# Multi-mixer attention blocks with gated feed-forward, using split float32 matmuls

A Trainium2 kernel in Tile, and a series of changes to it. Each change is traced through the code, then its result is given.

The kernel runs several attention mixers (`dilated`, `neighbours`, `mla`, `diff`, `swa`) and a gated feed-forward over 512 latent tokens, with 256 context tokens in the later layers. Each float32 operand of a projection is split into a high and a low part, and `mm3` adds three PE products into one PSUM tile. `attend` software-pipelines the units of a head: it emits the scores of one unit, then the rest of the preceding unit's `values`, and `fill` spreads the next head's projections and the gate projections between them. Tiles come from tagged rings (`hl` pages, `p` probabilities, `st` scratch, PSUM tags `mm`, `t`, `pv`, `s`), and a tile takes its slot at its first write. Waits between engines follow from which instruction writes and which reads the same bytes of a tile.

## The inputs

The reference program's inputs, by name, type and shape:

~~~text
x: float32 [1, 512, 1024]
c: float32 [1, 1024]
w_ada: float32 [1, 1024, 6144]
b_ada: float32 [1, 6144]
g_mix: float32 [1, 1024]
w_in: float32 [1, 1024, 5120]
rel_bias: float32 [32, 8]
na_rpb: float32 [1, 8, 15, 31]
w_branch_dil: float32 [1, 512, 1024]
w_branch_na: float32 [1, 512, 1024]
w_out: float32 [1, 1024, 1024]
g_ffn: float32 [1, 1024]
w_up: float32 [1, 1024, 5632]
conv_w: float32 [1, 3, 5632]
conv_b: float32 [1, 5632]
w_down: float32 [1, 2816, 1024]
g_final: float32 [1024]
c_2: float32 [1, 1024]
ctx_2: float32 [1, 256, 1024]
c_ctx_2: float32 [1024]
w_mod_2: float32 [2, 1024, 3072]
b_mod_2: float32 [2, 3072]
norm_g_2: float32 [2, 1024]
w_in_2: float32 [2, 1024, 11424]
mla_q_norm_2: float32 [2, 384]
mla_w_uq_2: float32 [2, 384, 768]
mla_kv_norm_2: float32 [2, 256]
mla_w_ukv_2: float32 [2, 256, 1536]
diff_lq1_2: float32 [2, 64]
diff_lk1_2: float32 [2, 64]
diff_lq2_2: float32 [2, 64]
diff_lk2_2: float32 [2, 64]
diff_subln_2: float32 [2, 128]
swa_sink_2: float32 [2, 16]
w_branch_2: float32 [2, 3, 1024, 1024]
w_out_2: float32 [2, 1024, 1024]
final_norm_2: float32 [1024]
~~~

## The kernel

This version passes the check below. Parts that the changes do not touch are left out, as marked.

~~~python
import math
from contextlib import ExitStack
import numpy as np
import concourse.bass as bass
import concourse.tile as tile
from concourse import mybir
F32 = mybir.dt.float32
F32R = mybir.dt.float32r
I32 = mybir.dt.int32
AF = mybir.ActivationFunctionType
ALU = mybir.AluOpType
AX = mybir.AxisListType
PSUM = bass.MemoryType.PSUM
DRAM = bass.MemoryType.DRAM
P = 128
D = 1024
S = 512
C = 256
KD = D // P
FF = 2816
NFF = FF // P
HALVES = ((0, 256), (256, 256))
EPS = 1e-6
NEG = -1e30
BIG = 3e38
# ... lines 26 to 29 left out
def _r(a, b):
    return np.arange(a, b)
def _units():
    u = []
    def add(name, width, fn):
        u.append((name, width, fn))
# ... lines 36 to 64 left out
    for l in range(2):
# ... lines 66 to 78 left out
        for g in range(4):
            def uq(i, l=l, g=g):
                w = i["mla_w_uq_2"][l]
                b0, b1 = 192 * g, 192 * g + 96
# ... lines 83 to 112 left out
def _swa_heads(j):
    return 8 * (j // 4) + j % 4, 8 * (j // 4) + 4 + j % 4
# ... lines 115 to 132 left out
def _consts():
# ... lines 134 to 141 left out
    c["lnc"] = np.tile(np.where(mult > 0, np.log(np.maximum(mult, 1)), NEG).astype(np.float32)[None], (8, 1))
# ... lines 143 to 221 left out
        nc.scalar.activation(hi[:, :n], raw[:, :n], AF.Copy)
        p.lo.tensor_tensor(lo[:, :n], raw[:, :n], hi[:, :n].bitcast(F32), op=ALU.subtract)
        return hi, lo
class Prog:
    def __init__(self, tc, A, out, stage=None):
        self.tc, self.nc, self.A, self.out, self.stage = tc, tc.nc, A, out, stage
        self.n = 0
        off, self.U = 0, {}
        for name, w, _ in _units():
            self.U[name] = (off, w)
            off += w * P
        self.lay, self.nvec = _vec_layout()
        self.bg, self.ahead, self.late = [], {}, []
        self.wide, self.turn = False, 0
        self.cur = None
        self.banks = dict(mm=3, t=1, pv=1, s=3)
        self.lo = self.nc.vector
        self.spare = 0
    def t(self, pool, shape, dt, tag, bufs=1):
        self.n += 1
        return pool.tile(shape, dt, tag=tag, name=f"{tag}_{self.n}", bufs=bufs)
    def ps(self, tag):
        if tag == "mm" and self.wide:
            self.turn += 1
            tag = ("mm", "s")[self.turn % 2]
        return self.t(self.pp, [P, 512], F32, tag, self.banks[tag])
    def page(self):
        return self.t(self.hlp, [P, 2, self.T], F32R, "hl", self.nhl)
    def f3(self):
        return self.t(self.fp, [P, self.T], F32, "f3", self.nf3)
    def p_(self):
        return self.t(self.fp, [P, self.T], F32, "p", self.np_)
    def st(self):
        return self.t(self.fp, [P, S], F32, "st", self.nst)
    def v(self, name, j=0, n=1):
        o, _ = self.lay[name]
        return self.vec[:, o + j:o + j + n]
    def w(self, name):
        return self.ahead.pop(name, None) or Weight(self, name)
    def load_ahead(self, names):
        for name in names:
            self.ahead[name] = Weight(self, name)
            self.ahead[name].cols(0, P)
    def mm3(self, ps, wh, wl, xh, xl, first, last):
        mm = self.nc.tensor.matmul
        mm(ps, wh, xh, start=first, stop=False)
        mm(ps, wl, xh, start=False, stop=False)
        mm(ps, wh, xl, start=False, stop=last)
    def proj(self, name, x, evac, kn=KD, m=P, ctx=False, k0=0, off=0, back=False, ranges=None):
        wt = self.w(name) if isinstance(name, str) else name
        for c0, n in ranges or ((0, S), (S, C))[:2 if ctx else 1][::-1 if back else 1]:
            ps = self.ps("mm")[:m, :n]
            cs = slice(c0, c0 + n)
            for k in range(kn):
                wh, wl = wt.cols(off + k * m, m)
                xh, xl = x[k0 + k] if isinstance(x[k0 + k], tuple) else (x[k0 + k][:, 0], x[k0 + k][:, 1])
                self.mm3(ps, wh, wl, xh[:, cs], xl[:, cs], k == 0, k == kn - 1)
                if k < kn - 1:
                    yield 3 * n * 0.424
            evac(ps, cs)
            yield 3 * n * 0.424
    def v_natural(self, name, x, evac, pairs, kn=KD):
        wt = self.w(name)
        for tks in pairs:
# ... lines 286 to 299 left out
            yield 3 * 109
    def split(self, dst_h, dst_l, src, scale=None):
        nc = self.nc
        if scale is None:
            nc.scalar.activation(dst_h, src, AF.Copy)
            nc.vector.tensor_tensor(dst_l, src, dst_h.bitcast(F32), op=ALU.subtract)
        else:
            nc.scalar.activation(dst_h, src, AF.Copy, scale=scale)
            nc.vector.scalar_tensor_tensor(dst_l, src, scale, dst_h.bitcast(F32), op0=ALU.mult, op1=ALU.subtract)
    def split_page(self, pg, src, cs, rows=slice(0, P), scale=None):
        self.split(pg[rows, 0, cs], pg[rows, 1, cs], src, scale)
    def run_all(self, gens):
        for g in gens:
            for _ in g:
                pass
    def run_pairs(self, gens, n=2):
        for i in range(0, len(gens), n):
            pair = gens[i:i + n]
            while pair:
                for g in list(pair):
                    if next(g, None) is None:
                        pair.remove(g)
    def fill(self, ns, *queues):
        while ns > 0:
            if self.cur is None:
                q = next((q for q in queues if q and (not isinstance(q[0], tuple) or q[0][0]())), None)
                if q is None:
                    return
                g = q.pop(0)
                self.cur = g[1] if isinstance(g, tuple) else g
            try:
                ns -= next(self.cur)
            except StopIteration:
                self.cur = None
    def attend(self, heads, opt, opt_ns):
        nu = sum(len(h[2]) for h in heads)
        pend = None
        for i, (_, _, units) in enumerate(heads):
            mand = heads[i + 1][0]() if i + 1 < len(heads) else []
            mns = heads[i + 1][1] if i + 1 < len(heads) else 0
            for s_, v_ in units:
                vals = pend() if pend else iter(())
                next(vals, None)
                s_()
                left = mns / len(units) + opt_ns / nu
                ns = left * 0.5
                self.fill(ns, mand, opt)
                for _ in vals:
                    left -= ns
                    self.fill(min(ns, left), mand, opt)
                pend = v_
                self.step_late()
                self.fill(left - ns, mand, opt)
                self.tick(1)
                self.step_late()
            self.finish(mand)
        for _ in pend():
            self.fill(2000, opt)
        while self.late:
            self.step_late()
            self.fill(2000, opt)
    def step_late(self):
        self.late = [g for g in self.late if next(g, 0) is None]
    def finish(self, queue):
        while queue:
            self.fill(1, queue)
        self.fill(1e9)
    def silu_row(self, name):
        nc = self.nc
        src = self.t(self.mp, [P, D], F32, "srow" + name)
        nc.sync.dma_start(src, bass.AP(tensor=self.A[name].tensor, offset=0, ap=[[0, P], [1, D]]))
        th = self.t(self.mp, [P, D], F32, "mraw", self.nraw)
        nc.scalar.activation(th, src, AF.Tanh, scale=0.5)
        nc.vector.scalar_tensor_tensor(src, th, 1.0, src, op0=ALU.add, op1=ALU.mult)
        return src
    def modvec(self, key, row, svecs, bias, outs, post=None, raws=None, pin=False):
        nc = self.nc
        def load(j):
# ... lines 378 to 383 left out
        for j in range(KD):
            while len(ready) < (2 if pin else 1) and j + len(ready) < KD:
                ready.append(load(j + len(ready)))
            raw = ready.pop(0)
            b = bias[:, j:j + 1]
            for i, (sv, out) in enumerate(zip(svecs, outs)):
                last = i == len(outs) - 1
                junk = raw if last else self.t(self.mp, [P, D], F32, "mt")
# ... lines 392 to 398 left out
    def tick(self, n=1):
        while n and self.bg:
            if next(self.bg[0], 0) == 0:
                self.bg.pop(0)
            else:
                n -= 1
    def drain(self):
        while self.bg:
            self.tick()
# ... lines 408 to 420 left out
    def gain(self, sc, g, o=slice(0, 8), g0=0):
        self.nc.vector.scalar_tensor_tensor(sc[:, o], sc[:, o], 1.0, self.v(g, g0, 8)[:, o], op0=ALU.add, op1=ALU.mult)
    def sumsq(self, acc, x, tmp, scale=1.0, eng=None):
        nc = self.nc
        sq = tmp()[:, :x.shape[-1]]
# ... lines 426 to 430 left out
    def sumsqs(self, xs, tmp):
# ... lines 432 to 434 left out
        return acc
    def tok_sum(self, acc, tag="t"):
        n = acc.shape[-1]
        ps = self.ps(tag)
        for t in range(n // P):
            self.nc.tensor.matmul(ps[:, t:t + 1], acc[:, t * P:t * P + P], self.ones[:, 0:1], start=True, stop=True)
        return ps[:, :n // P]
    def rstd(self, src, dim, src2=None, eps=None):
        nc = self.nc
        n = src.shape[-1]
        rt = self.t(self.sp, [P, 24], F32, "rstd", 3)
        v, r, q = rt[:, 0:n], rt[:, 8:8 + n], rt[:, 16:16 + n]
        if eps is None:
            nc.vector.tensor_scalar(out=v, in0=src, scalar1=1.0 / dim, scalar2=EPS, op0=ALU.mult, op1=ALU.add)
        else:
            nc.vector.scalar_tensor_tensor(v, src, 1.0 / dim, eps, op0=ALU.mult, op1=ALU.add)
        if src2 is not None:
            nc.vector.tensor_scalar(out=v, in0=v, scalar1=EPS, scalar2=None, op0=ALU.mult)
            nc.vector.scalar_tensor_tensor(v, src2, 1.0 / dim, v, op0=ALU.mult, op1=ALU.add)
        nc.vector.tensor_scalar(out=r.bitcast(I32), in0=v.bitcast(I32), scalar1=-0.5, scalar2=float(0x5f3759df),
                                op0=ALU.mult, op1=ALU.add)
        for _ in range(3):
            nc.vector.scalar_tensor_tensor(q, r, -0.5, v, op0=ALU.mult, op1=ALU.mult)
            nc.vector.tensor_tensor(q, q, r, op=ALU.mult)
            nc.vector.scalar_tensor_tensor(r, q, 1.5, r, op0=ALU.add, op1=ALU.mult)
        return r
    def bcast(self, r, tag="s"):
        n = r.shape[-1]
        ps = self.ps(tag)
        for t in range(n):
            self.nc.tensor.matmul(ps[:, t * P:t * P + P], r[:, t:t + 1].to_broadcast([P, P]), self.ident,
                                  start=True, stop=True)
        return ps[:, :n * P]
    def norm_tail(self, gens, xs, acc, ranges, tmp):
        rbs, r = [], None
        for i, (c0, n) in enumerate(ranges):
# ... lines 471 to 486 left out
    def small(self):
        return self.t(self.sp, [P, 16], F32, "m", 8)
    def scale_rows(self, p, r):
        if self.eng_norm == "act":
            self.nc.scalar.activation(p, p, AF.Copy, scale=r)
        else:
            self.nc.vector.tensor_scalar(out=p, in0=p, scalar1=r, scalar2=None, op0=ALU.mult)
    def biased_softmax(self, s, bias, n):
        nc = self.nc
        p = self.p_()[:, :n]
# ... lines 497 to 502 left out
        return p
    def values(self, pv, pp, chunks, stat):
        mm = self.nc.tensor.matmul
        grps, used = [], 513
        for c in chunks:
            w = P * len(c[0])
            if used + w > 512:
                grps.append([])
                used = 0
            grps[-1].append((used, w) + tuple(c))
            used += w
        parts = []
        def turn(grp):
            tp = self.ps("t")
            for o, _, ts, cols, _ in grp:
                for i, t in enumerate(ts):
                    self.nc.tensor.transpose(tp[:, o + i * P:o + i * P + P], pp[t][:, cols[i]:cols[i] + P], self.ident)
            n = grp[-1][0] + grp[-1][1]
            ph = self.t(self.vp, [P, 512], F32R, "pth", self.npt)
            pl = self.t(self.vp, [P, 512], F32R, "ptl", self.npt)
            self.split(ph[:, :n], pl[:, :n], tp[:, :n])
            parts.append((ph, pl))
        for grp in grps[:2]:
            turn(grp)
        yield
        for i, grp in enumerate(grps):
            ph, pl = parts[i]
            for x_, wide in ((ph, True), (pl, False)):
                for o, w, ts, _, key in grp:
                    dst = pv[:, ts[0] * P:ts[0] * P + w]
                    first = i == 0 and o == 0 and wide
                    last = i == len(grps) - 1 and o == grp[-1][0] and not wide
                    for sv in stat(key)[:2 if wide else 1]:
                        mm(dst, sv, x_[:, o:o + w], start=first, stop=last)
                        first = False
            if i + 2 < len(grps):
                turn(grps[i + 2])
            if i < len(grps) - 1:
                yield
    def fold_pair(self, pv, par, y, view=lambda a: a):
        nc = self.nc
        keep, move = (slice(0, 64), slice(64, P)) if par == 0 else (slice(64, P), slice(0, 64))
# ... lines 545 to 553 left out
    def vtile(self, i):
        return self.t(self.xp, [P, S], F32, f"x{i % KD}").bitcast(F32R)
    def dilated(self, h, line, opt, opt_ns):
        nc = self.nc
        ys, st = [], {}
        def prep(hd):
            if hd % 2:
                return []
            g = hd // 2
            q, k, lo = [self.page() for _ in range(3)]
            st["q", g], st["k", g] = q, (k, lo)
            ys.append(self.f3())
            def ev_q(ps, cs):
                self.put_q(q, ps[:, ::-1], cs, 0.125)
            def ev_k(ps, cs):
                self.split(k[:, 0], lo[:, 0], ps)
                self.stack_k((k, lo), S)
            gens = [self.proj(f"qd{g}", h, ev_q), self.proj(f"kd{g}", h, ev_k)]
            if g % 2 == 0:
                v = [self.vtile(2 * g + tk) for tk in range(4)]
                st["v", g] = st["v", g + 1] = v
                def ev(tks, ps):
                    for i, tk in enumerate(tks):
                        self.v_pairs(v[tk], ps[:, i * 256:i * 256 + 256])
                gens.append(self.v_natural(f"vd{g // 2}", h, ev, ((0, 1), (2, 3))))
            return gens
# ... lines 580 to 593 left out
            def values():
                if qp == 0:
                    st["pv"] = self.ps("pv")
                v = st["v", g]
                o = hd % 4 * 128
                yield from self.values(st["pv"][:, 256 * qp:256 * qp + 256], pp, [((0, 1), (c * P, c * P), c) for c in range(4)],
                            lambda c: (v[c][:, o:o + 128],))
                if qp:
                    self.fold_pair(st["pv"][:, ::-1], par, ys[g])
# ... lines 603 to 613 left out
        return ys
    def neighbours(self, h, opt, opt_ns):
        nc = self.nc
        ys, st = [], {}
# ... lines 618 to 621 left out
        def prep(hd):
            if hd % 2:
                return []
            g = hd // 2
            q, k, lo = [self.page() for _ in range(3)]
            st["q", g], st["k", g] = q, (k, lo)
            ys.append(self.f3())
            va = [self.vtile(2 * g + c) for c in range(2)]
            st["v", g] = va
            if g % 2 == 0:
                e = st["e", g // 2] = self.t(self.vp, [P, 1536], F32, "nae")
                nc.sync.dma_start(e, self.A["rpb"][g // 2])
            def ev_q(ps, cs):
                qt = self.st()
                nc.scalar.activation(own(qt), fwd(ps), AF.Copy)
                self.put_q(q, qt, cs, 0.125)
            def ev_k(ps, cs):
                self.split(own(k[:, 0]), own(lo[:, 0]), fwd(ps))
                self.stack_k((k, lo), S)
            def ev_v(ps, cs):
                vt = self.st()
                nc.scalar.activation(own(vt), fwd(ps), AF.Copy)
                for c in range(2):
                    tp = self.ps("t")
                    for i in range(2):
                        nc.tensor.transpose(tp[:, i * P:i * P + P], vt[:, (2 * c + i) * P:(2 * c + i) * P + P], self.ident)
                    self.v_pairs(va[c], tp[:, :256])
            return [self.proj(f"qn{g}", h, ev_q),
                    self.proj(f"kn{g}", h, ev_k),
                    self.proj(f"vn{g}", h, ev_v)]
# ... lines 652 to 672 left out
            def values():
                if qp == 0:
                    st["pv"] = self.ps("pv")
                va = st["v", g]
                both = [c for c in range(4) if all(a <= c < b for a, b in rng)]
                ch = [((0, 1), [(c - a) * P for a, _ in rng], c) for c in both]
                ch += [((i,), ((c - rng[i][0]) * P,), c) for i in range(2) for c in range(*rng[i]) if c not in both]
                yield from self.values(st["pv"][:, 256 * qp:256 * qp + 256], pp, ch, lambda c: (
                    va[c // 2][:, (c % 2) * 256 + par * 128:(c % 2) * 256 + par * 128 + 128],))
                if qp:
                    keep, move = (slice(0, 64), slice(64, P)) if par == 0 else (slice(64, P), slice(0, 64))
                    y, pv = fwd(ys[g]), own(st["pv"])
                    nc.scalar.activation(y[keep], pv[move], AF.Copy)
                    nc.vector.tensor_tensor(y[keep], pv[keep], y[keep], op=ALU.add)
# ... lines 687 to 693 left out
    def mixer1(self):
# ... lines 695 to 698 left out
        with ExitStack() as es:
            pool = lambda name, **kw: es.enter_context(tc.tile_pool(name=name, bufs=1, **kw))
# ... lines 701 to 762 left out
            def gate(j, b):
                def ev(ps, cs):
                    th = self.st()
                    nc.scalar.activation(th, ps, AF.Tanh, scale=0.5)
                    nc.sync.dma_start(tg[j][b], th)
# ... lines 768 to 781 left out
            for j in range(KD):
                wt = self.w(f"br{j}")
                tt, gens = [], []
                for b in range(2):
                    t_ = self.p_()
                    nc.sync.dma_start(t_, tg[j][b])
                    def ev(ps, cs, t_=t_):
                        nc.vector.scalar_tensor_tensor(t_, t_, 1.0, ps, op0=ALU.add, op1=ALU.mult)
                    gens.append(self.proj(wt, y, ev, kn=4, k0=4 * b, off=512 * b))
# ... lines 791 to 798 left out
            for j in range(KD):
                def ev(ps, cs, j=j):
                    nc.vector.scalar_tensor_tensor(x[j][:, cs], ps, ada[2][:, j:j + 1], x[j][:, cs],
                                                   op0=ALU.mult, op1=ALU.add)
                    nc.sync.dma_start(xq[j][:, cs], x[j][:, cs])
# ... lines 804 to 810 left out
    def ffn(self, x, xq, rbs, h, xd, x_close):
# ... lines 812 to 814 left out
        with ExitStack() as es:
            pool = lambda name, **kw: es.enter_context(tc.tile_pool(name=name, bufs=1, **kw))
# ... lines 817 to 827 left out
            self.mp = es.enter_context(tc.tile_pool(name="mp2", bufs=1, side="right"))
# ... lines 829 to 833 left out
            self.wide = True
            def by_halves(nm, ev):
                wt, ps = self.w(nm), self.ps("mm")
                for i, (c0, n_) in enumerate(HALVES):
# ... lines 838 to 844 left out
            def up_proj(nm, cj):
                u = tmp()
                def ev(ps, cs):
                    nc.scalar.activation(u, ps, AF.Identity, bias=cv[:, 132 + cj:133 + cj], scale=cv[:, 44 + cj:45 + cj])
                    nc.vector.scalar_tensor_tensor(u[:, 1:], ps[:, :S - 1], cv[:, cj:cj + 1], u[:, 1:],
                                                   op0=ALU.mult, op1=ALU.add)
                    nc.vector.scalar_tensor_tensor(u[:, :S - 1], ps[:, 1:], cv[:, 88 + cj:89 + cj], u[:, :S - 1],
                                                   op0=ALU.mult, op1=ALU.add)
# ... lines 853 to 891 left out
            for j in range(KD):
                x = h[j][:, 1, :S].bitcast(F32)
                def down(j=j, x=x):
                    xo = xos[j] = tmp()
                    nc.sync.dma_start(xo, xq[j])
                    def ev(ps, cs):
                        nc.vector.scalar_tensor_tensor(xo, ps, ada[5][:, j:j + 1], xo, op0=ALU.mult, op1=ALU.add)
                        nc.sync.dma_start(xd[j], xo)
                        nc.sync.dma_start(x, xo)
# ... lines 901 to 929 left out
            nc.vector.tensor_copy(self.rx, self.rstd(t1, D))
    def v_wide(self, name, x, pgs, kn):
        def ev(tks, ps):
            if tks[1] - tks[0] == 1:
                c = tks[0] % 3 * 256
                self.split_page(pgs[tks[0] // 3], ps, slice(c, c + 512))
            else:
                for i in range(2):
                    self.split_page(pgs[i], ps[:, i * 256:i * 256 + 256], slice(512, 768))
        return self.v_natural(name, x, ev, ((0, 1), (3, 4), (2, 5)), kn)
    def stat_wide(self, pgs, hc):
# ... lines 941 to 943 left out
        return stat
    def put_q(self, pg, src, cs, scale):
        nc = self.nc
        for r, o, c in ((slice(0, 64), slice(64, P), 0), (slice(64, P), slice(0, 64), 1)):
# ... lines 948 to 1001 left out
    def gates(self, l, r, h, ctx, ys, done):
        nc = self.nc
        tg = [self.t(self.dp, [P, S + C], F32, f"tg{l}{r}{j}") for j in range(KD)]
        def gm(j):
            def ev(ps, cs):
                th = self.st()[:, :ps.shape[-1]]
                nc.scalar.activation(th, ps, AF.Tanh, scale=0.5)
                nc.sync.dma_start(tg[j][:, cs], th)
            return self.proj(f"gm{l}{r}_{j}", h, ev, ctx=ctx)
        def zz(j):
            def ev(ps, cs):
                th = self.st()[:, :ps.shape[-1]]
                nc.scalar.activation(th, ps, AF.Tanh, scale=0.5)
                nc.vector.scalar_tensor_tensor(th, th, 1.0, ps, op0=ALU.add, op1=ALU.mult)
                nc.gpsimd.tensor_tensor(ys[j][:, cs], ys[j][:, cs], th, op=ALU.mult)
            return (lambda: j in done), self.proj(f"z{l}{r}_{j}", h, ev, ctx=ctx)
        return [gm(j) for j in range(KD)] + [zz(j) for j in range(KD)], tg
    def merge(self, l, r, ys, tg, ctx, acc):
        nc = self.nc
        n = S + C if ctx else S
        yp = []
        for j, y in enumerate(ys):
            if j % 2 == 0:
                pg = self.page()
            yr = (self.f3() if j else self.p_()).bitcast(F32R)
            self.split(pg[:, j % 2, :n], yr[:, :n], y[:, :n])
            yp.append((pg[:, j % 2], yr))
        sums = []
        for j in range(KD):
            t_ = self.p_()
            nc.sync.dma_start(t_[:, :n], tg[j][:, :n])
            if r:
                old = self.p_()
                nc.sync.dma_start(old[:, :n], acc[j][:, :n])
            def ev(ps, cs):
                nc.vector.scalar_tensor_tensor(t_[:, cs], t_[:, cs], 1.0, ps, op0=ALU.add, op1=ALU.mult)
            self.run_all([self.proj(f"br{l}{r}_{j}", yp, ev, ctx=ctx)])
            if r:
                nc.vector.tensor_tensor(t_[:, :n], t_[:, :n], old[:, :n], op=ALU.add)
            if r < 2:
                nc.sync.dma_start(acc[j][:, :n], t_[:, :n])
            else:
                pg = self.hpage(j)
                self.split_page(pg, t_[:, :n], slice(0, n))
                sums.append(pg)
        return sums
    def mla(self, l, h, ctx):
        nc = self.nc
        n = S + C
        self.eng_norm = "act"
        ys, done, st = [], set(), {}
        opt, tg = self.gates(l, 0, h, ctx, ys, done)
        opt_ns = 16 * 5200 * (1.5 if ctx else 1)
        lat, gens = [], []
        for nm, ng, tc_ in (("qc", 3, ctx), ("kvc", 2, True)):
            xs = [self.f3() for _ in range(ng)]
            gens += [self.proj(f"{nm}{l}_{i}", h, lambda ps, cs, x=xs[i]: nc.scalar.activation(x[:, cs], ps, AF.Copy),
                               ctx=tc_, back=l == 0 and tc_) for i in range(ng)]
            lat.append(xs)
        self.run_pairs(gens[:2])
        self.run_all(gens[2:])
        tab = []
        for e in range(2):
            tt = self.t(self.vp, [P, S], F32, "tab", 2)
            nc.sync.dma_start(tt, self.A["rope_m"][e])
            tab.append(tt)
        kt = [self.page() for _ in range(2)]
        kr = self.f3()
        def ev(ps, cs):
            if cs.start == 0:
                a = self.st()
                nc.vector.tensor_tensor(a[:64], ps, tab[1][:64], op=ALU.mult)
                nc.scalar.activation(kr[:32, cs], a[32:64], AF.Copy)
                nc.vector.tensor_tensor(kr[:32, cs], kr[:32, cs], a[:32], op=ALU.add)
            else:
                nc.scalar.activation(kr[:32, cs], ps[:32], AF.Copy)
        self.run_all([self.proj(f"kr{l}", h, ev, m=64, ctx=True)])
        nrm = []
        for xs, ng, g, tc_ in ((lat[0], 3, "mla_q_norm_2", ctx), (lat[1], 2, "mla_kv_norm_2", True)):
            nn = n if tc_ else S
            r = self.rstd(self.tok_sum(self.sumsqs([x[:, :nn] for x in xs], self.p_)), ng * P)
            if ng == 3:
                nc.vector.tensor_scalar(out=r, in0=r, scalar1=96.0 ** -0.5, scalar2=None, op0=ALU.mult)
            pgs = [self.page() for _ in range(ng)]
            for c0, c1 in ((0, S), (S, n))[:2 if tc_ else 1]:
                rb = self.bcast(r[:, c0 // P:c1 // P])
                for i in range(ng):
                    gc = self.v(g, ng * l + i)
                    x = xs[i][:, c0:c1]
                    nc.vector.tensor_tensor(x, x, rb, op=ALU.mult)
                    nc.scalar.activation(pgs[i][:, 0, c0:c1], x, AF.Copy, scale=gc)
                    nc.vector.scalar_tensor_tensor(pgs[i][:, 1, c0:c1], x, gc, pgs[i][:, 0, c0:c1].bitcast(F32),
                                                   op0=ALU.mult, op1=ALU.subtract)
            nrm.append(pgs)
        qn, kvn = nrm
        krp = self.page()
        self.split_page(krp, kr[:32], slice(0, n), rows=slice(0, 32))
        for pg, o in ((kt[0], 64), (kt[0], 96), (kt[1], 0), (kt[1], 32)):
            nc.sync.dma_start(pg[o:o + 32].bitcast(F32), krp[:32].bitcast(F32))
        head_ns = 16 * 5200 * (1.5 if ctx else 1) * 0.15
        self.fill(head_ns, opt)
        def prep(j):
            g, e = j // 2, j % 2
            gens = []
            if e == 0:
                def ev_k(ps, cs):
                    self.split_page(kt[0], ps[:64], cs, rows=slice(0, 64))
                    self.split_page(krp, ps[64:], cs, rows=slice(64, P))
                gens.append(self.proj(f"uk{l}_{g}", kvn, ev_k, kn=2, ctx=True))
                st["v", g] = [self.page() for _ in range(2)]
                gens.append(self.v_wide(f"ux{l}_{g}", kvn, st["v", g], 2))
            q = st["q", j] = self.page()
            ys.append(self.f3())
            def ev_q(ps, cs):
                a = self.st()[:, :ps.shape[-1]]
                if cs.start == 0:
                    nc.vector.tensor_tensor(a, ps, tab[e], op=ALU.mult)
                else:
                    nc.scalar.activation(a, ps, AF.Copy, scale=self.cmask[:, e:e + 1])
                self.split_page(q, a, cs)
            gens.append(self.proj(f"uq{l}_{j}", qn, ev_q, kn=3, ctx=ctx))
            if e:
                nc.gpsimd.tensor_copy(kt[1][64:], krp[64:])
            return gens
        def unit(j, q0, lt):
            e = j % 2
            pp = []
            def scores():
                p, s, r = self.exps(*self.scores((st["q", j], kt[e]), None, lt, q0))
                nc.vector.reciprocal(r, s)
                k0 = 0 if lt else S
                for t in range(2):
                    self.scale_rows(p[t][:, k0:], r[:, t:t + 1])
                pp.extend(p)
            def values():
                if q0 in (0, S):
                    st["pv"] = self.ps("pv")
                yield from self.values(st["pv"][:, q0 % S:q0 % S + 256], pp, self.all_chunks(lt),
                            self.stat_wide(st["v", j // 2], e * P))
                if q0 in (256, S):
                    c0, c1 = (0, S) if lt else (S, n)
                    nc.scalar.activation(ys[j][:, c0:c1], st["pv"][:, :c1 - c0], AF.Copy)
                    if q0 == (S if ctx else 256):
                        done.add(j)
            return scores, values
        heads = [(lambda j=j: prep(j), (8900 if j % 2 else 8900), [unit(j, *q) for q in self.qpairs(ctx)])
                 for j in range(KD)]
        self.run_pairs(heads[0][0]())
        yield
        self.attend(heads, opt, opt_ns - head_ns)
        yield ys, opt, tg
    def rope64(self, put, name, h, tab, ctx):
        nc = self.nc
        def ev(ps, cs):
            if cs.start:
                put(ps, cs)
                return
            a, b = self.st(), self.st()
            nc.scalar.activation(a, ps, AF.Copy)
            for q in range(4):
                nc.sync.dma_start(b[32 * q:32 * q + 32], a[32 * (q ^ 1):32 * (q ^ 1) + 32])
            nc.gpsimd.tensor_tensor(a, a, tab[0], op=ALU.mult)
            nc.vector.tensor_tensor(b, b, tab[1], op=ALU.mult)
            nc.vector.tensor_tensor(a, a, b, op=ALU.add)
            put(a, cs)
# ... lines 1167 to 1179 left out
    def diff(self, l, h, ctx):
# ... lines 1181 to 1200 left out
        def prep(j):
            q, k, lo = [self.page() for _ in range(3)]
            st["q", j], st["k", j] = q, (k, lo)
            st["eps", j] = self.t(self.sp, [P, 8], F32, "eps", 3)
            ys.append(self.f3())
            gens = [self.rope_q(q, f"dq{l}_{j}", h, tab, ctx), self.rope_k(k, lo, f"dk{l}_{j}", h, tab)]
            if j % 2 == 0:
                st["v", j // 2] = [self.page() for _ in range(2)]
                gens.append(self.v_wide(f"dv{l}_{j // 2}", h, st["v", j // 2], KD))
            return gens
        def unit(j, q0, lt):
            k0 = 0 if lt else S
            pp = []
            def scores():
                q, k = st["q", j], st["k", j]
                (p0, s0, e), (p1, s1, f) = [self.exps(*self.scores(mp, (q, k), lt, q0)) for mp in range(2)]
                nc.vector.reciprocal(f, s1)
                nc.vector.scalar_tensor_tensor(f, f, lm[:, 2:3], s0, op0=ALU.mult, op1=ALU.mult)
                for t in range(2):
                    nc.vector.scalar_tensor_tensor(p0[t][:, k0:], p1[t][:, k0:], f[:, t:t + 1], p0[t][:, k0:],
                                                   op0=ALU.mult, op1=ALU.add)
                nc.vector.scalar_tensor_tensor(st["eps", j][:, q0 // P:q0 // P + 2], s0, EPS, s0, op0=ALU.mult,
                                               op1=ALU.mult)
                pp.extend(p0)
            def values():
                if q0 in (0, S):
                    st["pv"] = self.ps("pv")
                pv = st["pv"]
                yield from self.values(pv[:, q0 % S:q0 % S + 256], pp, self.all_chunks(lt),
                            self.stat_wide(st["v", j // 2], j % 2 * P))
                if q0 in (256, S):
                    c0, c1 = (0, S) if lt else (S, n)
                    y = ys[j][:, c0:c1]
                    nc.scalar.activation(y, pv[:, :c1 - c0], AF.Copy)
                    def norm():
                        yield
                        sq = self.st()[:, :c1 - c0]
                        nc.scalar.activation(sq, y, AF.Square)
                        yield
                        ts = self.rstd(self.tok_sum(sq), P, eps=st["eps", j][:, c0 // P:c1 // P])
                        yield
                        rb = self.bcast(ts)
                        nc.vector.scalar_tensor_tensor(y, y, gd[:, 0:1], rb, op0=ALU.mult, op1=ALU.mult)
                        if q0 == (S if ctx else 256):
                            done.add(j)
                        yield
                    self.late.append(norm())
            return scores, values
        f = 1.5 if ctx else 1.0
        heads = [(lambda j=j: prep(j), 5200 * f + 7800 + (0 if j % 2 else 15700),
                  [unit(j, *q) for q in self.qpairs(ctx)]) for j in range(KD)]
        self.run_pairs(heads[0][0]())
        yield
        self.attend(heads, opt, 16 * 5200 * f)
        yield ys, opt, tg
    def swa(self, l, h, ctx):
        nc = self.nc
        n = S + C
        self.eng_norm = "act"
        ys, done, st = [], set(), {}
        opt, tg = self.gates(l, 2, h, ctx, ys, done)
        tab = self.rope_tab()
        sk = self.t(self.cp, [P, 32], F32, f"sink{l}")
# ... lines 1264 to 1269 left out
        def ev_v(tks, ps):
            for i, tk in enumerate(tks):
                self.v_pairs(vv[tk], ps[:, i * 256:i * 256 + 256])
        def prep(j):
            q = st["q", j] = self.page()
            ys.append(self.f3())
            gens = [self.rope_q(q, f"sq{l}_{j}", h, tab, ctx)]
            if j == 0:
                gens.append(self.v_natural(f"sv{l}", h, ev_v, ((0, 1), (2, 3), (4, 5))))
            return gens
        def unit(j, par, q0, lt):
            kk = j // 4
            hd = _swa_heads(j)[par]
            vs = slice(kk * 256 + par * 128, kk * 256 + par * 128 + 128)
            pp = []
            blk = [(max(ti - 1, 0), min(ti + 2, 4)) for ti in (q0 // P, q0 // P + 1)] if lt else []
            def scores():
                q, kp = st["q", j], kps[kk]
                m = self.small()
                ss = [self.ps("s")[:, :(b1 - b0) * P] for b0, b1 in blk]
                cs_ = self.ps("s")
                tl = [slice(q0 + t * P, q0 + t * P + P) for t in range(2)]
                self.products(par, (q, kp), [(s, tl[t], slice(b[0] * P, b[1] * P), (True, True))
                                             for t, (s, b) in enumerate(zip(ss, blk))]
                              + [(cs_[:, t * C:t * C + C], tl[t], slice(S, S + C), (t == 0, t == 1)) for t in range(2)])
                cv = cs_.rearrange("p (t k) -> p t k", t=2)
                pp.extend(self.p_() for _ in range(2))
                nk = [(b1 - b0) * P for b0, b1 in blk]
                for t in range(len(blk)):
                    mo = P if q0 + t == 0 else 0
                    for o, n_, s_, w in ((0, nk[t], ss[t], self.wmask[:, mo:mo + nk[t]]),
                                         (nk[t], C, cv[:, t], self.wmask[:, P:P + 1].to_broadcast([P, C]))):
                        nc.vector.tensor_tensor_reduce(
                            out=pp[t][:, o:o + n_], in0=s_, in1=w, scale=-1.0, scalar=BIG, op0=ALU.add, op1=ALU.min,
                            accum_out=m[:, (2 if o else 0) + t:(3 if o else 1) + t])
                if lt:
                    nc.vector.tensor_tensor(m[:, 2:4], m[:, 0:2], m[:, 2:4], op=ALU.min)
                else:
                    nc.vector.tensor_reduce(out=m[:, 2:4], in_=cv, axis=AX.X, op=ALU.max, negate=True)
                nc.vector.tensor_scalar(out=m[:, 2:4], in0=m[:, 2:4], scalar1=sk[:, 16 + hd:17 + hd], scalar2=None,
                                        op0=ALU.min)
                nc.scalar.activation(m[:, 8:10], m[:, 2:4], AF.Exp, bias=sk[:, hd:hd + 1])
                for t in range(2):
                    p = pp[t][:, :nk[t] + C] if lt else pp[t][:, S:]
                    nc.scalar.activation(p, p if lt else cv[:, t], AF.Exp, bias=m[:, 2 + t:3 + t],
                                         scale=-1.0 if lt else 1.0, accum_out=m[:, 6 + t:7 + t])
                nc.vector.tensor_tensor(m[:, 6:8], m[:, 6:8], m[:, 8:10], op=ALU.add)
                nc.vector.reciprocal(m[:, 10:12], m[:, 6:8])
                for t in range(2):
                    r = m[:, 10 + t:11 + t]
                    p = pp[t][:, :nk[t] + C] if lt else pp[t][:, S:]
                    if t:
                        nc.vector.tensor_scalar(out=p, in0=p, scalar1=r, scalar2=None, op0=ALU.mult)
                    else:
                        self.scale_rows(p, r)
            def values():
                if q0 in (0, S):
                    st["pv"] = self.ps("pv")
                pv = st["pv"]
                k0 = [(x1 - x0) * P for x0, x1 in blk] or (S, S)
                ch = [((0, 1), (k0[0] + c * P, k0[1] + c * P), 4 + c) for c in range(2)]
                if lt:
                    both = [b for b in range(4) if all(x0 <= b < x1 for x0, x1 in blk)]
                    ch += [((0, 1), [(b - x0) * P for x0, _ in blk], b) for b in both]
                    ch += [((t,), ((b - blk[t][0]) * P,), b) for t in range(2) for b in range(*blk[t]) if b not in both]
                yield from self.values(pv[:, q0 % S:q0 % S + 256], pp, ch, lambda b: (vv[b][:, vs],))
                if q0 in (256, S):
                    c0, c1 = (0, S) if lt else (S, n)
                    self.fold_pair(pv[:, :c1 - c0], par, ys[j][:, c0:c1])
                    if par and q0 == (S if ctx else 256):
                        done.add(j)
            return scores, values
        f = 1.5 if ctx else 1.0
        heads = [(lambda j=j: prep(j), 5200 * f, [unit(j, par, *q) for par in range(2) for q in self.qpairs(ctx)])
                 for j in range(KD)]
        self.run_pairs(heads[0][0]())
        yield
        self.attend(heads, opt, 16 * 5200 * f)
        yield ys, opt, tg
    def layer(self, l, h, xd, ctx):
        nc = self.nc
        n = S + C if ctx else S
        acc = [self.t(self.dp, [P, S + C], F32, f"acc{l}{j}") for j in range(KD)]
        fs = (self.mla, self.diff, self.swa)
        gens = [f(l, h, ctx) for f in fs]
        next(gens[0])
        for r, g in enumerate(gens):
            ys, opt, tg = next(g)
            self.finish(opt)
# ... lines 1359 to 1368 left out
        for j in range(KD):
            x = self.f3()
            def out(j=j, x=x):
# ... lines 1372 to 1375 left out
                if ctx:
                    nc.sync.dma_start(x[:, S:], self.A["ctx"][:, j, :])
                def ev(ps, cs):
                    nc.vector.scalar_tensor_tensor(x[:, cs], ps, self.mods[l][cs.start // S][2][:, j:j + 1], x[:, cs],
                                                   op0=ALU.mult, op1=ALU.add)
# ... lines 1381 to 1388 left out
    def block2(self, h, xd):
# ... lines 1390 to 1393 left out
        with ExitStack() as es:
            pool = lambda name, **kw: es.enter_context(tc.tile_pool(name=name, bufs=1, **kw))
# ... lines 1396 to 1422 left out
    def run(self):
        nc, tc, A = self.nc, self.tc, self.A
        with ExitStack() as es:
            pool = lambda name, **kw: es.enter_context(tc.tile_pool(name=name, bufs=1, **kw))
# ... lines 1427 to 1441 left out
            self.xp, self.mp = [e.enter_context(tc.tile_pool(name=nm, bufs=1, side="right"))
# ... lines 1443 to 1458 left out
def kernel(**inputs):
# ... lines 1460 to 1463 left out
    A = {n: nc.dram_tensor(f"in_{n}", a.shape, mybir.dt.from_np(a.dtype), kind="ExternalInput").ap()
         for n, a in arrays.items()}
    out = nc.dram_tensor("out_0", (KD, P, S), F32, kind="ExternalOutput").ap()
# ... lines 1467 to 1471 left out
~~~

## The check

Each version is built for the chip and then run in the instruction-level simulator with its race detector on. The run must end, and the outputs must be finite and agree with the reference within bounds. A version can fail by a data race (a PSUM bank conflict among them), a semaphore race, a deadlock, NaN or inf, wrong values, a read of memory that it has not written, or a refusal by the build. The simulator fills memory that was never written with NaN and refuses most reads of bytes that still belong to an earlier tile. Tile gives a tile its slot at its first write; tiles of one tag take their slots in the order in which the code first writes them, while other ready work may be reordered; a deadlock over slots is found when the kernel is built.

## Change 1, to the kernel above

~~~diff
--- before.py
+++ after.py
@@ -348,18 +348,18 @@
                     left -= ns
                     self.fill(min(ns, left), mand, opt)
                 pend = v_
-                self.step_late()
                 self.fill(left - ns, mand, opt)
                 self.tick(1)
-                self.step_late()
+                late, self.late = self.late, []
+                for g in late:
+                    if next(g, 0) is None:
+                        self.late.append(g)
             self.finish(mand)
         for _ in pend():
             self.fill(2000, opt)
         while self.late:
-            self.step_late()
-            self.fill(2000, opt)
-    def step_late(self):
-        self.late = [g for g in self.late if next(g, 0) is None]
+            self.late = [g for g in self.late if next(g, 0) is None]
+            self.fill(4000, opt)
     def finish(self, queue):
         while queue:
             self.fill(1, queue)
@@ -1231,12 +1231,10 @@
                 if q0 in (256, S):
                     c0, c1 = (0, S) if lt else (S, n)
                     y = ys[j][:, c0:c1]
+                    sq = self.st()[:, :c1 - c0]
+                    nc.scalar.activation(sq, pv[:, :c1 - c0], AF.Square)
                     nc.scalar.activation(y, pv[:, :c1 - c0], AF.Copy)
                     def norm():
-                        yield
-                        sq = self.st()[:, :c1 - c0]
-                        nc.scalar.activation(sq, y, AF.Square)
-                        yield
                         ts = self.rstd(self.tok_sum(sq), P, eps=st["eps", j][:, c0 // P:c1 // P])
                         yield
                         rb = self.bcast(ts)
@@ -1294,40 +1292,41 @@
                               + [(cs_[:, t * C:t * C + C], tl[t], slice(S, S + C), (t == 0, t == 1)) for t in range(2)])
                 cv = cs_.rearrange("p (t k) -> p t k", t=2)
                 pp.extend(self.p_() for _ in range(2))
-                nk = [(b1 - b0) * P for b0, b1 in blk]
-                for t in range(len(blk)):
+                for t, (b0, b1) in enumerate(blk):
+                    nk = (b1 - b0) * P
                     mo = P if q0 + t == 0 else 0
-                    for o, n_, s_, w in ((0, nk[t], ss[t], self.wmask[:, mo:mo + nk[t]]),
-                                         (nk[t], C, cv[:, t], self.wmask[:, P:P + 1].to_broadcast([P, C]))):
-                        nc.vector.tensor_tensor_reduce(
-                            out=pp[t][:, o:o + n_], in0=s_, in1=w, scale=-1.0, scalar=BIG, op0=ALU.add, op1=ALU.min,
-                            accum_out=m[:, (2 if o else 0) + t:(3 if o else 1) + t])
+                    nc.vector.tensor_tensor_reduce(
+                        out=pp[t][:, 0:nk], in0=ss[t], in1=self.wmask[:, mo:mo + nk], scale=-1.0, scalar=BIG,
+                        op0=ALU.add, op1=ALU.min, accum_out=m[:, t:t + 1])
+                nc.vector.tensor_reduce(out=m[:, 2:4], in_=cv, axis=AX.X, op=ALU.max, negate=True)
                 if lt:
                     nc.vector.tensor_tensor(m[:, 2:4], m[:, 0:2], m[:, 2:4], op=ALU.min)
-                else:
-                    nc.vector.tensor_reduce(out=m[:, 2:4], in_=cv, axis=AX.X, op=ALU.max, negate=True)
                 nc.vector.tensor_scalar(out=m[:, 2:4], in0=m[:, 2:4], scalar1=sk[:, 16 + hd:17 + hd], scalar2=None,
                                         op0=ALU.min)
                 nc.scalar.activation(m[:, 8:10], m[:, 2:4], AF.Exp, bias=sk[:, hd:hd + 1])
                 for t in range(2):
-                    p = pp[t][:, :nk[t] + C] if lt else pp[t][:, S:]
-                    nc.scalar.activation(p, p if lt else cv[:, t], AF.Exp, bias=m[:, 2 + t:3 + t],
-                                         scale=-1.0 if lt else 1.0, accum_out=m[:, 6 + t:7 + t])
+                    nc.scalar.activation(pp[t][:, S:], cv[:, t], AF.Exp, bias=m[:, 2 + t:3 + t],
+                                         accum_out=m[:, 6 + t:7 + t])
+                for t in range(2 if lt else 0):
+                    nk = (blk[t][1] - blk[t][0]) * P
+                    nc.scalar.activation(pp[t][:, 0:nk], pp[t][:, 0:nk], AF.Exp, bias=m[:, 2 + t:3 + t],
+                                         scale=-1.0, accum_out=m[:, 4 + t:5 + t])
                 nc.vector.tensor_tensor(m[:, 6:8], m[:, 6:8], m[:, 8:10], op=ALU.add)
+                if lt:
+                    nc.vector.tensor_tensor(m[:, 6:8], m[:, 4:6], m[:, 6:8], op=ALU.add)
                 nc.vector.reciprocal(m[:, 10:12], m[:, 6:8])
                 for t in range(2):
                     r = m[:, 10 + t:11 + t]
-                    p = pp[t][:, :nk[t] + C] if lt else pp[t][:, S:]
-                    if t:
-                        nc.vector.tensor_scalar(out=p, in0=p, scalar1=r, scalar2=None, op0=ALU.mult)
-                    else:
-                        self.scale_rows(p, r)
+                    if lt:
+                        nk = (blk[t][1] - blk[t][0]) * P
+                        nc.vector.tensor_scalar(out=pp[t][:, 0:nk], in0=pp[t][:, 0:nk], scalar1=r, scalar2=None,
+                                                op0=ALU.mult)
+                    self.scale_rows(pp[t][:, S:], r)
             def values():
                 if q0 in (0, S):
                     st["pv"] = self.ps("pv")
                 pv = st["pv"]
-                k0 = [(x1 - x0) * P for x0, x1 in blk] or (S, S)
-                ch = [((0, 1), (k0[0] + c * P, k0[1] + c * P), 4 + c) for c in range(2)]
+                ch = [((0, 1), (S + c * P, S + c * P), 4 + c) for c in range(2)]
                 if lt:
                     both = [b for b in range(4) if all(x0 <= b < x1 for x0, x1 in blk)]
                     ch += [((0, 1), [(b - x0) * P for x0, _ in blk], b) for b in both]
~~~

The change steps `late` once per unit, squares `pv` into `sq` before `norm` is queued, and keeps `swa`'s context probabilities at column `S` with their own sums. Two things are to be checked: whether `sq` can hold its `st` slot until `tok_sum` while filled work takes others, and whether `pp` and `m` give `values` every column it transposes, exponentiated and divided by the full row sum.

In `diff`, `values` writes `sq` and then `y` from `pv`, so `sq` holds the squares of the numbers in `y`, and queues `norm`. The iteration goes on to `self.fill(left - ns, mand, opt)`, `self.tick(1)` and one step of `norm`, which begins with `tok_sum(sq)`. Those matmuls take `sq`, `self.ones` and the `t` bank, whose earlier tile is freed by its own `split` or `rstd`. No filled `st` tile is among them: tiles filled after `sq` may wait for its slot, but the matmuls that free it never wait for them.

In `swa`, `nk` is 256 or 384, below `S` = 512. Columns `0:nk` receive negated masked scores, and `scale=-1.0` with bias `m` turns them into exponentials of score minus maximum. The context goes from `cv` straight to `pp[t][:, S:]` with the same bias. The sums in `m[:, 4:6]` and `m[:, 6:8]` and the sink term in `m[:, 8:10]` are added before the reciprocal, and both ranges are multiplied by `r`.

`ch` reads latent blocks inside `0:nk` and context blocks at 512 and 640, all written. With an empty `blk`, only `S:` is written and read.

Verdict: it passes the check.

Result: the version passed the check.

## Change 2, to the kernel above

~~~diff
--- before.py
+++ after.py
@@ -348,10 +348,12 @@
                     left -= ns
                     self.fill(min(ns, left), mand, opt)
                 pend = v_
-                self.step_late()
                 self.fill(left - ns, mand, opt)
                 self.tick(1)
-                self.step_late()
+                late, self.late = self.late, []
+                for g in late:
+                    if next(g, 0) is None:
+                        self.late.append(g)
             self.finish(mand)
         for _ in pend():
             self.fill(2000, opt)
@@ -1310,18 +1312,23 @@
                                         op0=ALU.min)
                 nc.scalar.activation(m[:, 8:10], m[:, 2:4], AF.Exp, bias=sk[:, hd:hd + 1])
                 for t in range(2):
-                    p = pp[t][:, :nk[t] + C] if lt else pp[t][:, S:]
-                    nc.scalar.activation(p, p if lt else cv[:, t], AF.Exp, bias=m[:, 2 + t:3 + t],
-                                         scale=-1.0 if lt else 1.0, accum_out=m[:, 6 + t:7 + t])
+                    nc.scalar.activation(pp[t][:, S:], cv[:, t], AF.Exp, bias=m[:, 2 + t:3 + t],
+                                         accum_out=m[:, 6 + t:7 + t])
+                for t in range(2 if lt else 0):
+                    nk = (blk[t][1] - blk[t][0]) * P
+                    nc.scalar.activation(pp[t][:, 0:nk], pp[t][:, 0:nk], AF.Exp, bias=m[:, 2 + t:3 + t],
+                                         scale=-1.0, accum_out=m[:, 4 + t:5 + t])
                 nc.vector.tensor_tensor(m[:, 6:8], m[:, 6:8], m[:, 8:10], op=ALU.add)
+                if lt:
+                    nc.vector.tensor_tensor(m[:, 6:8], m[:, 4:6], m[:, 6:8], op=ALU.add)
                 nc.vector.reciprocal(m[:, 10:12], m[:, 6:8])
                 for t in range(2):
                     r = m[:, 10 + t:11 + t]
-                    p = pp[t][:, :nk[t] + C] if lt else pp[t][:, S:]
-                    if t:
-                        nc.vector.tensor_scalar(out=p, in0=p, scalar1=r, scalar2=None, op0=ALU.mult)
-                    else:
-                        self.scale_rows(p, r)
+                    if lt:
+                        nk = (blk[t][1] - blk[t][0]) * P
+                        nc.vector.tensor_scalar(out=pp[t][:, 0:nk], in0=pp[t][:, 0:nk], scalar1=r, scalar2=None,
+                                                op0=ALU.mult)
+                    self.scale_rows(pp[t][:, S:], r)
             def values():
                 if q0 in (0, S):
                     st["pv"] = self.ps("pv")
~~~

The change steps `late` once per unit inside the loop of `attend` and, in `swa`, writes context exponentials to `pp[t][:, S:]` with separate row sums. Two things are to be checked: whether the context columns that `values` addresses through `k0` hold the normalised exponentials, and whether `sq` can keep its `st` slot over the longer gap before `tok_sum` reads it.

For `q0 = 0`, `blk` is (0, 2) and (0, 3), so the list `nk` is 256 and 384. The loop over `tensor_tensor_reduce` still writes the context scores, negated by `scale=-1.0`, to `pp[0][:, 256:512]` and `pp[1][:, 384:640]`. The new exponentials go from `cv` to `pp[t][:, S:]`, columns 512 to 768, and `self.scale_rows(pp[t][:, S:], r)` normalises those alone. `values` still uses `k0 = [(x1 - x0) * P for x0, x1 in blk] or (S, S)`, and so transposes the blocks at 256 and 384 of `pp[0]` and at 384 and 512 of `pp[1]`.

Three of these four blocks are negated raw scores, neither exponentiated nor divided. The fourth holds the first context block's probabilities but meets `vv[5]`. Every byte read was written, so nothing is refused, and the row sums in `m` are right.

In `diff`, `sq` now lives from one unit's step to the next. `tok_sum` needs `sq`, `self.ones` and the `t` bank, and no filled `st` tile, so its slot returns. The run ends with latent rows weighted by raw scores: wrong values.

Verdict: it gives wrong values.

Result: the version gave wrong values.

~~~text
output 0 (1, 512, 1024): relative error 1.433e+00 (under 2e-2 is asked for); farthest at (0, 226, 720): 22.64753532409668 for -19.016191482543945
~~~

## Change 3, on top of change 1

~~~diff
--- before.py
+++ after.py
@@ -1326,7 +1326,8 @@
                 if q0 in (0, S):
                     st["pv"] = self.ps("pv")
                 pv = st["pv"]
-                ch = [((0, 1), (S + c * P, S + c * P), 4 + c) for c in range(2)]
+                k0 = [(x1 - x0) * P for x0, x1 in blk] or (S, S)
+                ch = [((0, 1), (k0[0] + c * P, k0[1] + c * P), 4 + c) for c in range(2)]
                 if lt:
                     both = [b for b in range(4) if all(x0 <= b < x1 for x0, x1 in blk)]
                     ch += [((0, 1), [(b - x0) * P for x0, _ in blk], b) for b in both]
~~~

In `swa`, `values` now takes the context columns of `pp` from `k0`, the latent block widths, instead of from `S`; `scores` is unchanged. Two things are to be checked: whether the columns starting at `k0[0]` and `k0[1]` are those where `scores` leaves the context probabilities when `lt` is set, and whether the `(S, S)` fallback addresses the written columns when `blk` is empty.

`scores` writes `pp[t][:, 0:nk]` and `pp[t][:, S:]`, and nothing between them. For `q0 = 0` the blocks are (0, 2) and (0, 3), so `pp[1]` is written in columns 0 to 384 and 512 to 768. `k0` is 256 and 384, and the chunk with `c = 0` transposes `pp[1][:, 384:512]`, which no instruction writes.

A read without a writer has no producer to wait for. This transpose needs `self.ident` and the `t` bank, so it may be moved ahead of work that uses the same slot of the `p` ring. `merge` draws `old` from that ring and fills it with `nc.sync.dma_start(old[:, :n], acc[j][:, :n])`, across those columns. Engines synchronise only through semaphores (the Trainium skill, "Trainium Architecture — The Big Picture"), and none stands between that PE read and that DMA write.

The fallback is sound: an empty `blk` gives `(S, S)`, where `scores` wrote. A second fault, column 512 of `pp[1]` paired with `vv[5]`, would show only when outputs are compared. The race detector stops the run earlier, at the DMA into `old`.

Verdict: it fails with a data race.

Result: the version failed with a data race.

~~~text
RaceCondition: Single-core race (core 0)
WRITE(p_3631_18289) without proper synchronization with prior op READ(p_3717_18862) which is PE instruction #9718, but this WRITE is only synchronized with PE instructions through #9708. The current op is SDMA packets on HWDGE queue of SP (qSPDynamicHW) engines 0,1,2,3,4,5,6,7,8,9,10,11,12,13,14,15 (#874 on engine 0).
Prior Instruction I-18914 :  PE Matmult out=[dt.float32@t_3726_18912_set+128:[[512, 128], [1, 128]]] in=[dt.float32@ident_2_69_set:[[128, 128], [1, 128]], dt.float32@p_3717_18862_set+384:[[768, 128], [1, 128]]] start_tensor_calc=True stop_tensor_calc=True is_transpose=True tile_size=(128, 128) tile_position=(0, 0) 
[cut]
~~~
